# A change to a kernel

A Trainium2 kernel in raw Bass. Each change is traced through the code before it is run; then its result is given, and at the end why.

## The inputs

From the reference program:

~~~python
D_MODEL = 1024
BATCH = 1
SEQ = 512
DEPTH = 1
CTX_LEN = 256
GRID_W = 64
CONV_DIM = D_MODEL
CONV_K = 31
SSM_EXPAND = 2
SSM_INNER = SSM_EXPAND * D_MODEL
SSM_HEAD_DIM = 64
SSM_HEADS = SSM_INNER // SSM_HEAD_DIM
SSM_GROUPS = 8
SSM_HPG = SSM_HEADS // SSM_GROUPS
SSM_STATE = 128
SSM_CONV_K = 5
SSM_CHUNK = 128
SSM_GN = SSM_GROUPS * SSM_STATE
XBC_DIM = SSM_INNER + 2 * SSM_GN
D_FF = 4 * D_MODEL
N_BRANCH = 2
COL_XBC = 0
COL_DT = COL_XBC + XBC_DIM
COL_Z = COL_DT + 2 * SSM_HEADS
COL_GLU = COL_Z + SSM_INNER
COL_GATE = COL_GLU + 2 * CONV_DIM
PROJ_DIM = COL_GATE + N_BRANCH * D_MODEL
EPS = 1e-6
F32 = jnp.float32
_first_inputs = first_inputs
_narrow_inputs = first_inputs
HEAD_DIM = 64
RWKV_HEADS = 8
RWKV_WIDTH = RWKV_HEADS * HEAD_DIM
ATT_Q_HEADS = 8
ATT_KV_HEADS = 2
ATT_GROUP = ATT_Q_HEADS // ATT_KV_HEADS
ATT_WIDTH = ATT_Q_HEADS * HEAD_DIM
KV_WIDTH = ATT_KV_HEADS * HEAD_DIM
WINDOW = 128
BLOCK = 128
DECAY_LORA = 32
ICLR_LORA = 32
GATE_LORA = 96
def setup_inputs(seed=0):
    out = dict(first_inputs(seed))
    for name, value in second_inputs(seed + 1).items():
        if name != "x":
            out[name + "_2"] = value
    for name, value in third_inputs(seed + 2).items():
        if name != "x":
            out[name + "_3"] = value
    return out
def setup_inputs(seed=0):
    import zlib
    import numpy as np
    out = dict(_drawn_inputs(seed))
    spreads = {}
    factors = {'ssm_d': 8.0,
     'gm_ln_g_3': 25.981,
     'gm_ln_b_3': 28.152,
     'gm_b_s_3': 26.518,
     'fox_b_f_3': 48.616,
     'final_norm_g_3': 21.494,
     'ffn_norm_g_3': 3.256,
     'fox_w_o_3': 13.679,
     'ffn_conv_b_3': 3.16,
     'fox_w_qkvf_3': 4.993}
    for name, (base, spread) in spreads.items():
        noise = np.random.default_rng([zlib.crc32(name.encode()), seed]).standard_normal(out[name].shape)
        drawn = base * np.exp(spread * noise) if base else spread * noise
        out[name] = __import__('jax').numpy.asarray(drawn.astype(out[name].dtype))
    for name, factor in factors.items():
        out[name] = (out[name] * factor).astype(out[name].dtype)
    return out
~~~

## The kernel

This version passes the check below. Parts that the changes do not touch are left out, as marked.

~~~python
import math
from contextlib import ExitStack, contextmanager
import concourse.bass as bass
from concourse import mybir
F32 = mybir.dt.float32
F32R = mybir.dt.float32r
ALU = mybir.AluOpType
ACT = mybir.ActivationFunctionType
AX = mybir.AxisListType
P = 128
D = 1024
DB = D // P
T = 512
TC = 256
EPS = 1e-6
RING = 4
# ... lines 17 to 19 left out
        self.eng, self.sem, self.n = eng, sem, 0
        self.at = None
    def tick(self, ins):
        ins.then_inc(self.sem, 1)
        self.n += 1
        return self.n
# ... lines 26 to 34 left out
    def loop(self, iters, per):
        base = self.n
        with self.eng.Fori(0, iters) as i:
            self.at = (i, base, per)
            yield i
            assert self.n - base == per, (self.n - base, per)
        self.at = None
        self.n = base + per * iters
class Stage:
# ... lines 44 to 47 left out
    def sb_twice(self, name, shape):
        with self.nc.sbuf_tensor(f"{self.name}_{name}", shape, F32) as whole:
# ... lines 50 to 53 left out
    def sem(self, name):
        self.sems.append(self.nc.alloc_semaphore(f"{self.name}_{name}"))
        return self.sems[-1]
# ... lines 57 to 62 left out
        self.rows, self.first, self.loads = 0, {}, []
    def add(self, name, *pieces):
        n = pieces[0][1].shape[0]
        self.first[name] = self.rows
# ... lines 67 to 81 left out
def allocate_core(nc, ctx, ins):
    core = Core()
    core.nc, core.ins = nc, ins
    sb = lambda name, shape: ctx.enter_context(nc.sbuf_tensor(name, shape, F32))
    core.ident = sb("ident", [P, P])
    core.mean_of_width = sb("mean_of_width", [P, P])
    core.mean_of_head = sb("mean_of_head", [P, P])
    core.eps = sb("eps", [P, 1])
    core.resid = sb("resid", [P, DB, T])
    par = core.par = Params()
# ... lines 92 to 119 left out
    core.columns = sb("columns", [P, par.tiles * P])
    core.mod = sb("mod", [P, 6 * DB, 2])
    core.cond = sb("cond", [P, DB, 2])
    core.eps2 = sb("eps_squared", [P, 1])[:]
    core.small, core.small_used = sb("small", [P, T]), 0
    core.few = lambda n, rows=P: few_columns(core, n, rows)
    arena = core.arena = Arena(nc, "arena", ARENA)
    core.xs, core.normed, core.ssm_gate = arena.f(XS_AT, XB), arena.f(TOKENS_AT, DB), arena.f(SSM_GATE_AT, DB)
    flat = arena.f(FLATS_AT, ATT_AT - FLATS_AT).rearrange("p b t -> p (b t)")
    wide = 3 * RWB * (T + 1)
    core.shifted = flat[:, 0:wide].rearrange("p (b t) -> p b t", b=3 * RWB)
    core.lora = flat[:, wide:wide + 2 * (T + 1)].rearrange("p (b t) -> p b t", b=2)
    left = wide + 2 * (T + 1)
    core.masks = {"joins": flat[:, left:left + (1 + len(LEVELS)) * P].rearrange("p (n t) -> p n t", t=P)}
    left += (1 + len(LEVELS)) * P
    for name in ("first_join", "upper", "upto"):
        core.masks[name] = flat[:, left:left + P]
        left += P
    core.masks["window"] = arena.f(WINDOW_AT, 2).rearrange("p b (c t) -> p (b c) t", t=2 * P)
    core.att = arena.f(ATT_AT, RWB + 2)
    core.r7 = {n: arena.f(SECOND_AT + k * RWB, RWB) for k, n in enumerate(("lw", "en", "bonus", "g", "eg", "a", "kk", "kn"))}
# ... lines 141 to 145 left out
def column(core, name, k=0, n=1):
    first = core.par.first[name]
# ... lines 148 to 151 left out
SSM_HEADS = SSM_GROUPS * SSM_HPG
SSM_INNER = SSM_HEADS * SSM_P
XB = SSM_INNER // P
BB = SSM_GROUPS
CH = T // P
# ... lines 157 to 161 left out
CONV_K, SHORT_K = 31, 5
# ... lines 163 to 167 left out
def ssd_stage(core, cum_dram, xs, bc_dram, cxb_dram, dt, dta, normed, ssm_gate):
    nc, w_in = core.nc, core.ins["w_in"][0]
    st = Stage(nc, "ssd")
    H, G, R, N = SSM_HEADS, SSM_GROUPS, SSM_HPG, SSM_N
    W = R * SSM_P
    GB = W // P
# ... lines 174 to 181 left out
    over = sb("exp_chunk", [P, CH, 2 * H])
# ... lines 183 to 193 left out
    state = sb("state", [P, 2, CH, W])
# ... lines 195 to 199 left out
    ones, after, before = mix[:, 4, 0, :], mix[:, 4, 1, :], mix[:, 4, 2, :]
# ... lines 201 to 216 left out
    y_done, ys, y_turned, outs = st.sem("y_products"), st.sem("y_sums"), st.sem("y_turned"), st.sem("group_out")
# ... lines 218 to 224 left out
    with nc.Block() as block:
# ... lines 226 to 288 left out
        def _(pe):
# ... lines 290 to 317 left out
            pe.sem_inc(y_done, 8)
            pe.sem_inc(cb_done, 1)
            with pe.Fori(0, G) as g:
# ... lines 321 to 366 left out
                for c in range(CH):
# ... lines 368 to 372 left out
                    ins.then_inc(y_done, 1)
# ... lines 374 to 377 left out
                    ins.then_inc(y_done, 1)
# ... lines 379 to 386 left out
        def _(act):
# ... lines 388 to 397 left out
            with act.Fori(0, G) as g:
                act.wait_ge(weighted, g * 6 + 6)
                for k, out in enumerate((x_tm[:, 0:2, :], x_tm[:, 2:4, :], b_tm[:], xc_tm[:], bc_tm[:])):
                    act.wait_ge(turned, g * 5 + (5 + k + 1))
                    out = out.rearrange("p c w -> p (c w)")
                    act.activation(out, turn[k % 2][:, 0:out.shape[-1]], ACT.Copy).then_inc(taken, 1)
# ... lines 404 to 417 left out
                act.activation(at(ssm_gate, g), side_banks[0][:, :].unsqueeze(1), ACT.Sigmoid).then_inc(side_emptied, 1)
        @block.vector
        def _(dve):
# ... lines 421 to 433 left out
            for half in range(2):
                rows = slice(64 * half, 64 * half + 64)
# ... lines 436 to 438 left out
            with order.loop(G, 2 * (CH - 1) + 2 * CH + GB + 4) as g:
                dve.wait_ge(cb_done, g + 2)
                view = cb_bank[:, :].rearrange("p (c t) -> p c t", c=CH)
# ... lines 442 to 449 left out
                dve.tensor_copy(state[:, 1, CH - 1, :], state_bank[:, W:2 * W]).then_inc(states, 1)
                for j in range(CH - 1):
                    dve.wait_ge(states, g * 4 + (j + 1))
                    for d in range(2):
                        c = j if d == 0 else CH - 1 - j
                        decay = heads(over, c, c + 1, d, g)
                        mark = order.tick(dve.tensor_tensor(off[:, d:d + 1, :].rearrange("p c (r x) -> p c r x", r=R),
                                          state[:, d, c:c + 1, :].rearrange("p c (r x) -> p c r x", r=R), decay, ALU.mult))
                    dve.wait_ge(state_done, g * 4 + (j + 2))
                    order.wait(mark)
                    dve.tensor_tensor(state[:, 0, j + 1, :], off[:, 0, :], state_bank[:, 0:W], ALU.add)
                    dve.tensor_tensor(state[:, 1, CH - 2 - j, :], off[:, 1, :], state_bank[:, W:2 * W], ALU.add).then_inc(states, 1)
                for c in range(CH):
                    dve.wait_ge(y_done, g * 8 + (8 + 2 * c + 1))
# ... lines 464 to 469 left out
                    mark = order.tick(dve.tensor_tensor(y_tm[:, c, :], off[:, 0, :], off[:, 1, :], ALU.add))
                    dve.wait_ge(y_done, g * 8 + (8 + 2 * c + 2))
                    order.wait(mark)
                    dve.tensor_tensor(y_tm[:, c, :], y_tm[:, c, :], diag_banks[c % 2][:, 0:W], ALU.add).then_inc(ys, 1)
                dve.wait_ge(y_turned, g + 1)
                for b in range(GB):
                    x_b = at(xs, g * GB + b)
                    y_b = turn[b][:, :].unsqueeze(1)
                    mark = order.tick(dve.scalar_tensor_tensor(x_b, x_b, skip[:, bass.ds(g * GB + b, 1)], y_b, ALU.mult, ALU.add))
                dve.wait_ge(side_emptied, g * 3 + (3 + GB))
                order.wait(mark)
# ... lines 481 to 484 left out
def first_block(core, scratch):
    nc, ins, arena = core.nc, core.ins, core.arena
    flat = lambda n: arena.f(Front.DT_AT + 2 * n, 2).rearrange("p b t -> p (b t)")[0:2 * SSM_HEADS, 0:T + TC]
    dt, dta = flat(0), flat(1)
    front_blocks(core, ins["x"][0], ins["ctx"][0], scratch, dt, dta)
    with nc.sbuf_tensor("arena_first", [P, Front.RING_AT, T], F32, align_bytes=SLOT):
# ... lines 491 to 493 left out
HEAD = 64
RW = 512
RWB = RW // P
# ... lines 497 to 501 left out
KVW = 128
COL_GATE2 = COL_ATT + RW + 2 * KVW
GN_EPS = 64e-5
QH, KVH, NEG = 8, 2, -1e30
LEVELS = (2, 4, 8, 16, 32)
NH = RW // HEAD
GB2 = 2 * DB
def build_masks(core, order, masks, place):
    pool = order.eng
    rows = lambda half: slice(64 * half, 64 * half + 64)
    window, joins, first_join, upper, upto = (masks[n] for n in ("window", "joins", "first_join", "upper", "upto"))
    same, full = [place[:, 0, n * P:(n + 1) * P] for n in range(2)], place[:, 0, 2 * P:3 * P]
# ... lines 514 to 516 left out
    mark = order.tick(pool.affine_select(out=window[:, 1:CH, 0:P], in_=window[:, 1:CH, 0:P], compare_op=ALU.is_gt, fill=NEG,
                                         base=0, pattern=[[0, CH - 1], [1, P]], channel_multiplier=-1))
    order.wait(mark)
    order.then(pool.affine_select(out=window[:, :, P:2 * P], in_=window[:, :, P:2 * P], compare_op=ALU.is_ge, fill=NEG,
                                  base=0, pattern=[[0, CH], [-1, P]], channel_multiplier=1))
    order.then(pool.affine_select(out=full, in_=full, compare_op=ALU.is_ge, fill=0.0, base=0, pattern=[[1, P]], channel_multiplier=-1))
    order.then(pool.tensor_copy(same[0], core.ident[:]))
    order.then(pool.memset(upto, 0.0))
    for half in range(2):
        order.then(pool.tensor_copy(upto[rows(half), rows(half)], full[rows(half), rows(half)]))
    order.then(pool.tensor_tensor(upper, upto, core.ident[:], ALU.subtract))
    for n in range(1 + len(LEVELS)):
        m = 2 << n
        now, before = same[(n + 1) % 2], same[n % 2]
        order.then(pool.memset(now, 1.0))
        grid = now.rearrange("p (b t) -> p b t", t=m)
        order.then(pool.affine_select(out=grid, in_=grid, compare_op=ALU.is_ge, fill=0.0, base=0, pattern=[[-m, P // m], [0, m]], channel_multiplier=1))
        order.then(pool.affine_select(out=grid, in_=grid, compare_op=ALU.is_ge, fill=0.0, base=m - 1, pattern=[[m, P // m], [0, m]], channel_multiplier=-1))
# ... lines 535 to 538 left out
    order.then(pool.tensor_tensor(first_join, first_join, joins[:, 0, :], ALU.subtract))
def branch_stage(core):
    nc, ins = core.nc, core.ins
    st = Stage(nc, "branch")
    r7, masks = core.r7, core.masks
    y, y_att = r7["lw"], r7["en"]
    NH2 = NH // 2
    shifted, att, arena = core.shifted, core.att, core.arena
    flat = lambda ap: ap.rearrange("p b t -> p (b t)")
# ... lines 548 to 556 stand in the diff
    state = [arena.f(place + 13 + n, 1)[:, 0, :].rearrange("p (b t) -> p b t", b=RWB) for n in range(2)]
    sinks = core.few(QH)
# ... lines 559 to 566 stand in the diff
    k_place = shifted[:, RWB:2 * RWB, 1:T + 1].rearrange("p (x n) (h t) -> p x n h t", x=2, h=NH2)
    rb_t, rk_t = k_place[:, 0, :, :, :], k_place[:, 1, :, :, :]
    eg = r7["eg"]
    inv = eg.rearrange("p (x n) (h t) -> p x n h t", x=2, h=NH2)
    x_c = ab_t[:, 0, :, :].rearrange("p h t -> p (h t)")
    u_c = ab_t[:, 1, :, :].rearrange("p h t -> p (h t)")
    banks = st.banks(8)
    w1_bank, t_bank, spare = banks[0:2], banks[2:4], banks[4]
    score_bank, pt_bank, o_bank = banks[5], banks[6], banks[7]
    sem = st.sem
# ... lines 577 to 589 stand in the diff
    NP = 10
    N1 = 2 * len(LEVELS)
    NT = 2 + 2 * N1 - 2
    fill_bank = lambda n: (w1_bank + t_bank)[n % 4]
    wide = lambda m, n=NH2: m.unsqueeze(1).to_broadcast([P, n, P])
    heads = lambda bank: bank[:, :].rearrange("p (h t) -> p h t", h=NH2)
    def added(n, half, turned_too):
        return 2 + 4 * n + (2 if turned_too else 0) + half + 1 - (2 if n == len(LEVELS) - 1 else 0)
    with nc.Block() as block:
        @block.sync
        def _(sp):
            sp.dma_start(sinks, ins["attn_sinks_2"].to_broadcast([P, QH])).then_inc(sinks_in, 16)
        @block.gpsimd
        def _(pool):
# ... lines 604 to 611 stand in the diff
                order.then(pool.tensor_copy(over[rows(half), :, :, half:half + 1], ends))
            pool.sem_inc(pre_over, 1)
            pool.sem_inc(pre_pool, 1)
            pool.sem_inc(prods, NP)
            pool.sem_inc(scored, 4)
            pool.sem_inc(pv_done, 4)
            pool.sem_inc(x_done, 2)
# ... lines 619 to 642 stand in the diff
                    pool.tensor_tensor(joined_ab[:, n, :, :, :].rearrange("p x h t -> p (x h) t"), ab_t.rearrange("p x h t -> p (x h) t"),
                                       wide(joins[:, n + 1, :], NH), ALU.mult).then_inc(joined, 1)
        @block.tensor
        def _(pe):
            for t in range(CH):
                ins_ = pe.transpose(banks[5][:, t * P:(t + 1) * P], att[:, RWB + 1, t * P:(t + 1) * P], core.ident[:])
            ins_.then_inc(pre_pe, 1)
            for j in range(KVH):
                for half in range(2):
                    ins_ = pe.matmul(banks[6 + j][rows(half), :], core.ident[:, HEAD * j:HEAD * (j + 1)], att[:, RWB, :], start=True, stop=True)
                ins_.then_inc(pre_pe, 1)
# ... lines 654 to 664 stand in the diff
                for n in range(4):
                    ins_ = pe.transpose(pt_bank[:, n * P:(n + 1) * P], s[hp % 2][:, n // 2, n % 2 * P:(n % 2 + 1) * P], core.ident[:])
# ... lines 667 to 713 stand in the diff
                for n in range(len(LEVELS)):
                    pe.wait_ge(joined, i * len(LEVELS) + (n + 1))
                    for x in range(2):
                        pe.wait_ge(t_added, i * NT + (x + 1 if n == 0 else added(n - 1, x, False)))
                        if n == 0:
                            pe.wait_ge(masked, i * NP + NP)
                        for h in range(NH2):
                            ins_ = pe.matmul(w1_bank[x][:, h * P:(h + 1) * P], joined_ab[:, n, x, h, :], inv[:, 0, x, h, :], start=True, stop=True)
                        ins_.then_inc(w1_done, 1)
                    last = n == len(LEVELS) - 1
                    for x in range(2):
# ... lines 725 to 728 left out
                        for h in range(NH2):
                            ins_ = pe.matmul(w1_bank[x][:, h * P:(h + 1) * P], inv[:, 1, x, h, :], w1[x][:, h, :], start=True, stop=True)
                        ins_.then_inc(t_done, 1)
                    for x in range(2):
                        if last:
                            pe.wait_ge(t_added, i * NT + added(n - 1, x, True))
                        for h in range(NH2):
                            ins_ = pe.matmul(t_bank[x][:, h * P:(h + 1) * P], w1[x][:, h, :], inv[:, 1, x, h, :], start=True, stop=True)
                        ins_.then_inc(t_done, 1)
                    if n >= 1:
                        weighted_sum(i, n - 1)
                    if n <= 2:
                        scores(i, n + 1)
                def stay_busy(count):
                    for n in range(count):
                        pe.matmul(t_bank[1][:, n % 4 * P:(n % 4 + 1) * P], core.ident[:], core.resid[:, n % DB, 0:P], start=True, stop=True)
                value = lambda h: v_tm[:, h * HEAD:(h + 1) * HEAD]
                for h in range(NH):
                    x_out = w1_bank[0][:, h * HEAD:(h + 1) * HEAD]
                    pe.matmul(x_out, ak_t[:, h // NH2, h % NH2, :], value(h), start=h == 0, stop=False)
                for h in range(NH):
                    y_out = spare[rows(h % 2), h // 2 * P:(h // 2 + 1) * P]
                    pe.matmul(y_out, value(h), rk_t[:, h // NH2, h % NH2, :], start=h < 2, stop=False)
                for par in range(2):
                    p, now = rows(par), state[par]
                    if par:
                        stay_busy(7)
                    pe.wait_ge(s_ready, i * 2 + (par + 1))
                    for b in range(RWB):
                        ins_ = pe.matmul(w1_bank[0][p, b * P:(b + 1) * P], a_i[:, b, p], now[:, b, :], start=False, stop=b == RWB - 1)
                    ins_.then_inc(x_done, 1)
                    for b in range(RWB):
                        pe.matmul(spare[:, b * P + 64 * par:b * P + 64 * par + 64], now[:, b, :], r_i[:, b, p], start=False, stop=False)
                    pe.wait_ge(x_copied, i * 2 + (par + 1))
                    if par == 0:
                        pe.wait_ge(t_added, i * NT + NT)
                    pe.sem_inc(held, 1)
                    for h in range(NH):
                        ins_ = pe.matmul(w1_bank[1][p, h * HEAD:(h + 1) * HEAD], inv[p, 1, h // NH2, h % NH2, p],
                                         x_c[p, h * HEAD:(h + 1) * HEAD], start=True, stop=True)
                    ins_.then_inc(u_done, 1)
                    stay_busy(3)
                    pe.wait_ge(u_copied, i * 2 + (par + 1))
                    for b in range(RWB):
                        f = slice(b * P, (b + 1) * P)
                        pe.matmul(t_bank[0][:, f], b_tm[p, f], u_c[p, f], start=True, stop=False)
                        ins_ = pe.matmul(t_bank[0][:, f], k_tm[p, f], v_tm[p, f], start=False, stop=True)
                    ins_.then_inc(s_done, 1)
                for h in range(NH):
                    y_out = spare[rows(h % 2), h // 2 * P:(h // 2 + 1) * P]
                    ins_ = pe.matmul(y_out, u_c[:, h * HEAD:(h + 1) * HEAD], rb_t[:, h // NH2, h % NH2, :], start=False, stop=h >= NH - 2)
                ins_.then_inc(y_done, 1)
        @block.scalar
        def _(act):
            act.wait_ge(pre_pe, 1)
            act.activation(v_tm_att[:, 1:1 + CH, :], banks[5][:, :].rearrange("p (c t) -> p c t", c=CH), ACT.Copy).then_inc(pre_copy, 1)
            for j in range(KVH):
                act.wait_ge(pre_pe, 2 + j)
# ... lines 787 to 793 stand in the diff
                for n in range(len(LEVELS)):
                    for x in range(2):
                        act.wait_ge(w1_done, i * N1 + (N1 + 2 * n + x + 1))
                        act.activation(w1[x], heads(w1_bank[x]), ACT.Copy).then_inc(w1_copied, 1)
                    if n <= 3:
                        act.wait_ge(top_ready, i * 4 + (n + 1))
                        buf = n % 2
                        for half in range(2):
                            act.activation(s[buf][:, half, :], s[buf][:, half, :], ACT.Exp, bias=top[buf][:, half:half + 1],
                                           accum_out=den[buf][:, half:half + 1]).then_inc(exps, 1)
                        act.activation(sink_e[buf], sink_e[buf], ACT.Exp).then_inc(exps, 1)
                    if n >= 1:
# ... lines 806 to 812 stand in the diff
                    act.activation(x_c[p, :], w1_bank[0][p, :], ACT.Copy).then_inc(x_copied, 1)
# ... lines 814 to 825 stand in the diff
            dve.wait_ge(pre_over, 1)
            dve.sem_inc(s_masked, 1)
            dve.sem_inc(s_ready, 1)
            def softmax_top(i, hp):
# ... lines 830 to 836 stand in the diff
                order.then(dve.tensor_tensor(top[buf], top[buf], sinks[:, h:h + 2], ALU.min))
                dve.tensor_tensor(sink_e[buf], top[buf], sinks[:, h:h + 2], ALU.subtract).then_inc(top_ready, 1)
            def softmax_end(i, hp):
                buf = hp % 2
                dve.wait_ge(exps, i * 12 + (3 * hp + 3))
# ... lines 842 to 849 stand in the diff
                for x in range(2):
                    pair(x, ab_t[:, x, :, :], upper)
                for x in range(2):
                    pair(2 + x, inv[:, 0, x, :, :], first_join)
                dve.wait_ge(masked, i * NP + 4)
                for x in range(2):
                    order.tick(dve.tensor_tensor(inv[:, 1, x, :, :], ab_t[:, x, :, :], wide(joins[:, 0, :]), ALU.mult))
                order.wait(order.n)
                for x in range(2):
                    order.tick(dve.tensor_tensor(inv[:, 1, x, :, :], inv[:, 1, x, :, :], wide(core.ident[:]), ALU.add))
                order.wait(order.n)
                for x in range(2):
                    dve.tensor_tensor(inv[:, 0, x, :, :], inv[:, 0, x, :, :], wide(core.ident[:]), ALU.add).then_inc(t_added, 1)
                for n, (dst, m) in enumerate(((ak_t, upper), (rb_t, upto), (rk_t, upto))):
                    for x in range(2):
                        pair(4 + 2 * n + x, dst[:, x, :, :], m[:])
                softmax_top(i, 0)
                for n in range(len(LEVELS)):
                    last = n == len(LEVELS) - 1
                    for which, bank in ((1, t_bank),) if last else ((0, w1_bank), (1, t_bank)):
                        for x in range(2):
                            done = 4 * n + (0 if last else 2 * which) + x + 1
                            dve.wait_ge(t_done, i * (NT - 2) + done)
                            dst = inv[:, which, x, :, :]
                            dve.tensor_tensor(dst, dst, heads(bank[x]), ALU.add).then_inc(t_added, 1)
                    if n <= 3:
                        softmax_end(i, n)
                    if n <= 2:
                        softmax_top(i, n + 1)
                for par in range(2):
# ... lines 880 to 886 stand in the diff
    st.close()
E3 = 2 * D
EB3 = E3 // P
GROUPS3, GDIM = 8, 256
LN_EPS = 1e-5
F3 = 2 * D
FB3 = F3 // P
FH = 16
NEG3 = -1e30
FIRST_AT, RING_AT, WORK_AT, SECOND_AT, EXTRA_AT, NORMED_AT, ARENA = 0, 32, 44, 50, 72, 82, 98
XS_AT, TOKENS_AT, SSM_GATE_AT = 0, 16, 24
FLATS_AT, ATT_AT, WINDOW_AT, LORA_AT = 0, 17, 23, 25
class Arena:
    def __init__(self, nc, name, blocks):
        self.nc, self.name, self.blocks, self.pieces = nc, name, blocks, 0
    def piece(self, first, n, dtype):
        assert first + n <= self.blocks
        self.pieces += 1
        with ExitStack() as ctx:
            if first:
                ctx.enter_context(self.nc.sbuf_tensor(f"{self.name}_before{self.pieces}", [P, first, T], F32, align_bytes=SLOT))
            held = ctx.enter_context(self.nc.sbuf_tensor(f"{self.name}{self.pieces}", [P, n, T], dtype, align_bytes=SLOT))
        return held[:]
    def f(self, first, n):
        return self.piece(first, n, F32)
# ... lines 912 to 924 left out
class Flow:
    AHEAD = 2
    def __init__(self, st, arena, first, banks, jobs):
        per = STEP_COLS // T
        flat = lambda ap: ap.rearrange("p b t -> p (b t)")
# ... lines 930 to 962 left out
    def load(self, sp, jobs, first=0, end=None):
        for j in jobs:
            for s in range(first, end or j.steps):
# ... lines 966 to 969 left out
                kb, k0 = j.cuts[part], j.first_row[part]
                src = j.w.rearrange("(k p) n -> p k n", p=P)[:, k0:k0 + kb, group * j.cols:(group + 1) * j.cols]
                dst = self.raw[g % RING][:, 0:kb * j.cols].rearrange("p (k n) -> p k n", k=kb)
                sp.dma_start(dst, src).then_inc(self.landed[g % RING], 16)
    def split_high(self, act, q):
# ... lines 975 to 980 left out
        kb, cols = self.shape(g)
        act.activation(self.high[q % self.AHEAD][:, 0:kb * cols], self.raw[g % RING][:, 0:kb * cols], ACT.Copy).then_inc(self.high_done, 1)
    def split_low(self, dve, q):
# ... lines 984 to 987 left out
        kb, cols = self.shape(g)
        dve.tensor_tensor(self.low[g % RING][:, 0:kb * cols], self.raw[g % RING][:, 0:kb * cols],
                          self.high[q % self.AHEAD][:, 0:kb * cols].bitcast(F32), ALU.subtract).then_inc(self.low_done, 1)
    def bank(self, j, n):
        return self.banks[(j.bank0 + n) % len(self.banks)][0:j.m, 0:j.cols if j.tokens else j.widths[n % j.units]]
    def multiply(self, pe, j, after=None):
# ... lines 994 to 1025 left out
        self.core, self.arena, self.st = core, core.arena, Stage(core.nc, name)
# ... lines 1027 to 1034 left out
class Front:
    DT_AT, RING_AT, HIGH_AT, LOW_AT, CONTEXT_AT, PAD_AT, BC_AT, EV_AT, COND_AT, CXB_AT, PROD_AT = 32, 36, 48, 56, 64, 72, 84, 88, 89, 90, 94
# ... lines 1037 to 1040 left out
    def __init__(self, core, x, ctx_in, u_dram, bc_dram, cxb_dram):
        self.core, self.x, self.ctx_in, self.u_dram, self.bc_dram, self.cxb_dram = core, x, ctx_in, u_dram, bc_dram, cxb_dram
        nc, arena, ins = core.nc, core.arena, core.ins
        st = self.st = Stage(nc, "front")
        sem = st.sem
        flat = lambda ap: ap.rearrange("p b t -> p (b t)")
# ... lines 1047 to 1062 left out
        self.one, self.a_exp = core.few(1, 2 * SSM_HEADS), core.few(1, 2 * SSM_HEADS)
        self.banks = st.banks(8)
        self.ada_banks, self.mod_bank = self.banks[5:7], self.banks[7]
        self.zeroed, self.constants, self.params_in = sem("zeroed"), sem("constants"), sem("params_in")
# ... lines 1067 to 1084 left out
        one = lambda w, by, ready=None: Work(w, [lat], (DB,), P, by=by, ready=ready)
        two = lambda w, n: Work(w, [lat, con], (DB,), P, by="dve", ready=None if n else con_ready, ready_at=1, widths=(T, TC))
# ... lines 1087 to 1106 left out
    def sync(self, sp):
# ... lines 1108 to 1112 left out
        for b in range(DB):
            if b in self.POOL_B:
                sp.wait_ge(self.pool_conv, (self.POOL_B.index(b) + 1) * (CONV_K - 1))
            else:
                sp.wait_ge(self.v_conv, [c for pair in self.DVE_PAIRS for c in pair].index(b) + 1)
# ... lines 1118 to 1120 left out
        core = self.core
# ... lines 1122 to 1128 left out
        for half in range(2):
# ... lines 1130 to 1136 left out
        for half in self.halves:
            pool.memset(half, 0.0).then_inc(self.padded, 1)
        order = Order(pool, self.pool_conv)
# ... lines 1140 to 1147 left out
        core, flow, units = self.core, self.flow, self.units
        tiles = core.par.tiles
# ... lines 1150 to 1227 left out
        core, flow, units, par = self.core, self.flow, self.units, self.core.par
        order = Order(act, self.a_order)
        act.wait_ge(self.zeroed, 1)
        for tile, row, n, col, ap in par.loads:
# ... lines 1232 to 1256 left out
        context, taps, before = 0, 0, None
# ... lines 1258 to 1314 left out
        core = self.core
# ... lines 1316 to 1335 left out
        core, flow, order = self.core, self.flow, Order(act, self.dt_parts)
# ... lines 1337 to 1341 left out
        order.n = 0
        flow.wait_emptied(act, j, 1)
        order.then(act.activation(self.dta, self.dt, ACT.Abs, bias=column(core, "ssm_dt_bias")[0:H2, :]))
        order.then(act.activation(self.dta, self.dta, ACT.Exp, scale=-1.0))
# ... lines 1346 to 1348 left out
        core, flow, units = self.core, self.flow, self.units
        order = self.order = Order(dve, self.v_order)
        tiles = core.par.tiles
# ... lines 1352 to 1372 left out
        both = lambda name, k, n: column(core, name, k, n).unsqueeze(2).to_broadcast([P, n, 2])
# ... lines 1374 to 1418 left out
        core, flow, order = self.core, self.flow, self.order
        out, out_c = self.places(n)
        rows = [(out, 0, T, self.centered)] + ([(out_c, 1, TC, self.centered_c)] if out_c is not None else [])
# ... lines 1422 to 1440 left out
        core, order = self.core, self.order
# ... lines 1442 to 1485 left out
    def __init__(self, rg, name, weight, from_done, whole=False, before=None):
        self.rg, self.core, self.weight, self.from_done, self.whole, self.before = rg, rg.core, weight, from_done, whole, before
        sem = lambda what: rg.st.sem(f"{name}_{what}")
        self.high_done, self.low_done, self.squared, self.added = sem("high"), sem("low"), sem("squared"), sem("added")
        self.summed, self.rooted, self.ready = sem("summed"), sem("rooted"), sem("factor")
        self.per = 2 if before else 1
        self.sums = self.per * (DB - 1) + (1 if before else 0)
# ... lines 1493 to 1535 left out
    def root(self, act, bank, n=1, eps=None):
        act.wait_ge(self.summed, n)
        act.activation(self.rg.rms, bank[:, :], ACT.Sqrt, bias=eps or self.core.eps[:]).then_inc(self.rooted, 1)
    def root_of_tokens(self, act, bank, n, eps=None):
# ... lines 1540 to 1550 left out
        self.rg, sem = rg, lambda what: rg.st.sem(f"{name}_{what}")
        arena = rg.arena
        self.whole, self.low, self.high = arena.f(FIRST_AT, F2B), arena.r(FIRST_AT, F2B), arena.r(SECOND_AT, F2B)
        self.silu_done, self.high_done, self.low_done, self.resid_done = sem("silu"), sem("hidden_high"), sem("hidden_low"), sem("resid")
        self.order = sem("vector_order")
# ... lines 1556 to 1568 left out
        before = self.into.before
# ... lines 1570 to 1579 left out
        before = self.into.before
# ... lines 1581 to 1600 left out
        order = Order(dve, self.order)
# ... lines 1602 to 1837 left out
class ConvFfn:
    RAW, TAPS = 4, 3
# ... lines 1840 to 1966 left out
    def rows(self, half):
        return slice(self.DH * half, self.DH * half + self.DH)
# ... lines 1969 to 2961 left out
~~~

## The check

Each version is built for the chip and then run in the instruction-level simulator with its race detector on. The run must end, and the outputs must be finite and agree with the reference within bounds. A version can fail by a data race, a semaphore race, a deadlock, NaN or inf, wrong values, a read of memory that it has not written, or a refusal by the build. The simulator fills memory that was never written with NaN and refuses most reads of bytes that still belong to an earlier tile.

## Change 1, to the kernel above

~~~diff
--- before.py
+++ after.py
@@ -548,9 +548,7 @@
     place = NORMED_AT
     kd = flat(arena.f(place, 3))[:, 0:KVH * (P + T)].rearrange("p (h t) -> p h t", h=KVH)
     v_tm_att = flat(arena.f(place + 3, 2))[:, 0:(1 + CH) * KVW].rearrange("p (c w) -> p c w", c=1 + CH)
-    v_i = flat(arena.f(place + 3, 2))[:, (1 + CH) * KVW:(3 + CH) * KVW].rearrange("p (c w) -> p c w", c=2)
     window, joins, first_join, upper, upto = (masks[n] for n in ("window", "joins", "first_join", "upper", "upto"))
-    q_z = arena.f(place + 5, 2).rearrange("p x (b t) -> p x b t", b=RWB)
     s = [arena.f(place + 7 + n, 1)[:, 0, :].rearrange("p (h k) -> p h k", h=2) for n in range(2)]
     pt = [arena.f(place + 9 + n, 1)[:, 0, :].rearrange("p (n t) -> p n t", n=4) for n in range(2)]
     w1 = [arena.f(place + 11 + n, 1)[:, 0, :].rearrange("p (h t) -> p h t", h=NH2) for n in range(2)]
@@ -559,8 +557,6 @@
     top, den, sink_e = ([core.few(2) for n in range(2)] for what in range(3))
     over = core.few(RWB * 2 * CH * 2).rearrange("p (b c x) -> p b c x", b=RWB, c=2 * CH)
     place = LORA_AT
-    a_i, r_i, w_i = (arena.f(place + n, 1)[:, 0, :].rearrange("p (b t) -> p b t", b=RWB) for n in range(3))
-    b_z, k_z = (arena.f(place + 3 + 2 * n, 2).rearrange("p x (b t) -> p x b t", b=RWB) for n in range(2))
     b_tm, k_tm, v_tm = (arena.f(place + 7 + n, 1)[:, 0, :] for n in range(3))
     ab_t, ak_t = (arena.f(place + 10 + 2 * n, 2).rearrange("p x (h t) -> p x h t", h=NH2) for n in range(2))
     joined_ab = arena.f(place + 14, 2 * len(LEVELS)).rearrange("p (n x) (h t) -> p n x h t", x=2, h=NH2)
@@ -577,13 +573,12 @@
     v_order, p_order = sem("vector_order"), sem("pool_order")
     sinks_in, pre_pool, zeroed, pre_pe = sem("sinks_in"), sem("constants"), sem("zeroed"), sem("kv_products")
     pre_copy, pre_over = sem("kv_copied"), sem("state_decay_ready")
-    b_staged, a_staged, r_staged = sem("b_k_v_staged"), sem("a_staged"), sem("r_staged")
     turned, token_major = sem("factors_turned"), sem("factors_token_major")
     prods, masked, joined = sem("pair_products"), sem("pair_masked"), sem("joins_masked")
     w1_done, w1_copied, t_done, t_added = sem("join_products"), sem("join_copied"), sem("inverse_products"), sem("inverse_added")
     x_done, x_copied, u_done, u_copied = sem("rhs_products"), sem("rhs_copied"), sem("u_products"), sem("u_copied")
     s_done, s_ready, y_done, y_copied = sem("state_products"), sem("state_ready"), sem("y_products"), sem("y_copied")
-    q_staged, v_staged, scored, s_masked, top_ready = sem("q_staged"), sem("v_staged"), sem("scores_done"), sem("scores_masked"), sem("score_max_ready")
+    scored, s_masked, top_ready = sem("scores_done"), sem("scores_masked"), sem("score_max_ready")
     exps, probs, p_turned, p_copied = sem("exps"), sem("probs_ready"), sem("probs_turned_done"), sem("probs_copied")
     pv_done, o_copied, held = sem("pv_products"), sem("attention_copied"), sem("products_held")
     rows = lambda par: slice(64 * par, 64 * par + 64)
@@ -604,8 +599,7 @@
             order = Order(pool, p_order)
             order.tick(pool.memset(kd[:, :, 0:P], 0.0))
             order.tick(pool.memset(v_tm_att[:, 0:1, :], 0.0))
-            for buf in (q_z, over):
-                mark = order.tick(pool.memset(buf, 0.0))
+            mark = order.tick(pool.memset(over, 0.0))
             order.wait(mark)
             for half in range(2):
                 ends = eg[rows(half), :, :].rearrange("p b (c t) -> p b c t", t=HEAD)[:, :, :, HEAD - 1:HEAD]
@@ -619,24 +613,7 @@
             pool.sem_inc(y_done, 1)
             pool.sem_inc(w1_done, N1)
             pool.wait_ge(pre_copy, 3)
-            pool.wait_ge(zeroed, 3)
-            with pool.Fori(0, CH) as i:
-                pool.wait_ge(prods, i * NP + NP)
-                for n, (src, dst) in enumerate(((r7["a"], b_z), (r7["kn"], k_z))):
-                    for half in range(2):
-                        pool.tensor_copy(dst[rows(half), half, :, :], src[rows(half), :, bass.ds(i * P, P)]).then_inc(b_staged, 1)
-                        pool.wait_ge(b_staged, i * 5 + (2 * n + half + 1))
-                pool.tensor_copy(w_i, shifted[:, 2 * RWB:3 * RWB, bass.ds(i * P + 1, P)]).then_inc(b_staged, 1)
-                pool.wait_ge(scored, i * 4 + 4)
-                for half in range(2):
-                    pool.tensor_copy(q_z[rows(half), half, :, :], att[rows(half), 0:RWB, bass.ds(i * P, P)]).then_inc(q_staged, 1)
-                    pool.wait_ge(q_staged, i * 2 + (half + 1))
-                pool.wait_ge(pv_done, i * 4 + 4)
-                pool.tensor_copy(v_i, v_tm_att[:, bass.ds(i, 2), :]).then_inc(v_staged, 1)
-                pool.wait_ge(x_done, i * 2 + 2)
-                pool.tensor_copy(a_i, r7["kk"][:, :, bass.ds(i * P, P)]).then_inc(a_staged, 1)
-                pool.wait_ge(y_done, i + 1)
-                pool.tensor_copy(r_i, shifted[:, 0:RWB, bass.ds(i * P + 1, P)]).then_inc(r_staged, 1)
+            for i in range(CH):
                 pool.wait_ge(t_added, i * NT + 2)
                 pool.wait_ge(w1_done, i * N1 + N1)
                 for n in range(len(LEVELS)):
@@ -654,11 +631,10 @@
             pe.wait_ge(pre_copy, 3)
             pe.wait_ge(pre_pool, 1)
             def scores(i, hp):
-                pe.wait_ge(q_staged, i * 2 + 2)
                 pe.wait_ge(s_masked, i * 4 + (hp + 1))
                 for half in range(2):
-                    ins_ = pe.matmul(score_bank[:, half * 2 * P:(half + 1) * 2 * P], q_z[:, half, hp, :],
-                                     kd[:, hp // 2, bass.ds(i * P, 2 * P)], start=True, stop=True)
+                    ins_ = pe.matmul(score_bank[:, half * 2 * P:(half + 1) * 2 * P], att[rows(half), hp, i * P:(i + 1) * P],
+                                     kd[rows(half), hp // 2, i * P:(i + 2) * P], start=True, stop=True)
                 ins_.then_inc(scored, 1)
             def weighted_sum(i, hp):
                 pe.wait_ge(probs, i * 4 + (hp + 1))
@@ -667,47 +643,39 @@
                 ins_.then_inc(p_turned, 1)
                 if hp == 0:
                     pe.wait_ge(o_copied, i + 1)
-                    pe.wait_ge(v_staged, i + 1)
                 pe.wait_ge(p_copied, i * 4 + (hp + 1))
                 kv = hp // 2
                 for half in range(2):
                     for kb in range(2):
-                        ins_ = pe.matmul(o_bank[rows(half), hp * P:(hp + 1) * P], v_i[:, kb, kv * HEAD:(kv + 1) * HEAD],
+                        ins_ = pe.matmul(o_bank[rows(half), hp * P:(hp + 1) * P], v_tm_att[:, i + kb, kv * HEAD:(kv + 1) * HEAD],
                                          pt[hp % 2][:, 2 * half + kb, :], start=kb == 0, stop=kb == 1)
                 ins_.then_inc(pv_done, 1)
-            with pe.Fori(0, CH) as i:
+            pe.wait_ge(zeroed, 1)
+            for i in range(CH):
+                now_of = lambda buf, first=0: buf[:, :, first + i * P:first + (i + 1) * P]
+                a_i, b_i, k_i = now_of(r7["kk"]), now_of(r7["a"]), now_of(r7["kn"])
+                r_i, w_i = now_of(shifted[:, 0:RWB, :], 1), now_of(shifted[:, 2 * RWB:3 * RWB, :], 1)
                 def fill(n):
                     if 4 <= n < 7:
                         pe.wait_ge(token_major, i * 3 + (n - 3))
                     elif n >= 7:
                         pe.wait_ge(masked, i * NP + (n - 6))
                     return fill_bank(n)
-                pe.wait_ge(b_staged, i * 5 + 5)
                 pe.wait_ge(s_ready, i * 2 + 1)
                 pe.wait_ge(y_copied, i + 1)
-                for n, src in enumerate((b_z, k_z, w_i)):
+                for n, src in enumerate((b_i, k_i, w_i)):
                     bank = fill(n)
                     for b in range(RWB):
-                        out = bank[:, b * P:(b + 1) * P]
-                        if src is w_i:
-                            ins_ = pe.transpose(out, src[:, b, :], core.ident[:])
-                        else:
-                            for half in range(2):
-                                ins_ = pe.matmul(out, src[:, half, b, :], core.ident[:], start=half == 0, stop=half == 1)
+                        ins_ = pe.transpose(bank[:, b * P:(b + 1) * P], src[:, b, :], core.ident[:])
                     ins_.then_inc(turned, 1)
-                pe.wait_ge(a_staged, i + 1)
-                whole = lambda buf: lambda half, b: buf[:, b, :]
-                one = lambda buf: lambda half, b: buf[:, half, b, :]
+                of_head = lambda buf, head: buf[rows(head % 2), head // 2, :]
                 n = 3
-                for left, right in ((one(b_z), whole(a_i)), (whole(a_i), one(b_z)), (one(k_z), whole(a_i)),
-                                    (one(b_z), whole(r_i)), (one(k_z), whole(r_i))):
-                    if n == 9:
-                        pe.wait_ge(r_staged, i + 1)
+                for left, right in ((b_i, a_i), (a_i, b_i), (k_i, a_i), (b_i, r_i), (k_i, r_i)):
                     for x in range(2):
                         bank = fill(n)
                         for h in range(NH2):
                             head = x * NH2 + h
-                            ins_ = pe.matmul(bank[:, h * P:(h + 1) * P], left(head % 2, head // 2), right(head % 2, head // 2), start=True, stop=True)
+                            ins_ = pe.matmul(bank[:, h * P:(h + 1) * P], of_head(left, head), of_head(right, head), start=True, stop=True)
                         ins_.then_inc(prods, 1)
                         n += 1
                 scores(i, 0)
@@ -787,7 +755,7 @@
                 act.activation(kd[:, j, P:P + T], banks[6 + j][:, :], ACT.Copy).then_inc(pre_copy, 1)
             act.sem_inc(o_copied, 1)
             act.sem_inc(y_copied, 1)
-            with act.Fori(0, CH) as i:
+            for i in range(CH):
                 for n, dst in enumerate((b_tm, k_tm, v_tm)):
                     act.wait_ge(turned, i * 3 + (n + 1))
                     act.activation(dst, fill_bank(n)[:, :], ACT.Copy).then_inc(token_major, 1)
@@ -806,7 +774,7 @@
                         act.wait_ge(p_turned, i * 4 + n)
                         act.activation(pt[(n - 1) % 2].rearrange("p n t -> p (n t)"), pt_bank[:, :], ACT.Copy).then_inc(p_copied, 1)
                 act.wait_ge(pv_done, i * 4 + 8)
-                act.activation(y_att[:, :, bass.ds(i * P, P)], o_bank[:, :].rearrange("p (b t) -> p b t", b=RWB), ACT.Copy).then_inc(o_copied, 1)
+                act.activation(y_att[:, :, i * P:(i + 1) * P], o_bank[:, :].rearrange("p (b t) -> p b t", b=RWB), ACT.Copy).then_inc(o_copied, 1)
                 for par in range(2):
                     p = rows(par)
                     act.wait_ge(x_done, i * 2 + (par + 3))
@@ -814,12 +782,11 @@
                     act.wait_ge(u_done, i * 2 + (par + 1))
                     act.activation(u_c[p, :], w1_bank[1][p, :], ACT.Copy).then_inc(u_copied, 1)
                 act.wait_ge(y_done, i + 2)
-                act.activation(y[:, :, bass.ds(i * P, P)], spare[:, :].rearrange("p (b t) -> p b t", b=RWB), ACT.Copy).then_inc(y_copied, 1)
+                act.activation(y[:, :, i * P:(i + 1) * P], spare[:, :].rearrange("p (b t) -> p b t", b=RWB), ACT.Copy).then_inc(y_copied, 1)
         @block.vector
         def _(dve):
             order = Order(dve, v_order)
-            for buf in (state[0], b_z, k_z):
-                dve.memset(buf, 0.0).then_inc(zeroed, 1)
+            dve.memset(state[0], 0.0).then_inc(zeroed, 1)
             dve.wait_ge(sinks_in, 16)
             order.then(dve.tensor_scalar(sinks, sinks, -1.0, None, ALU.mult))
             dve.wait_ge(pre_pool, 1)
@@ -830,7 +797,7 @@
                 buf, h = hp % 2, 2 * hp
                 dve.wait_ge(scored, i * 4 + (4 + hp + 1))
                 view = score_bank[:, :].rearrange("p (h k) -> p h k", h=2)
-                dve.scalar_tensor_tensor(s[buf], view, HEAD ** -0.5, window[:, bass.ds(i, 1), :].to_broadcast([P, 2, 2 * P]),
+                dve.scalar_tensor_tensor(s[buf], view, HEAD ** -0.5, window[:, i:i + 1, :].to_broadcast([P, 2, 2 * P]),
                                          ALU.mult, ALU.add).then_inc(s_masked, 1)
                 dve.wait_ge(s_masked, i * 4 + (hp + 2))
                 order.then(dve.tensor_reduce(top[buf], s[buf], axis=AX.X, op=ALU.max, negate=True))
@@ -842,8 +809,7 @@
                 order.then(dve.tensor_tensor(den[buf], den[buf], sink_e[buf], ALU.add))
                 order.then(dve.reciprocal(den[buf], den[buf]))
                 dve.tensor_tensor(s[buf], s[buf], den[buf].unsqueeze(2).to_broadcast([P, 2, 2 * P]), ALU.mult).then_inc(probs, 1)
-            PER = 4 * 4 + 2 * 2 + 2
-            with order.loop(CH, PER) as i:
+            for i in range(CH):
                 def pair(n, dst, m):
                     dve.wait_ge(prods, i * NP + (NP + n + 1))
                     dve.tensor_tensor(dst, heads(fill_bank(n + 3)), wide(m), ALU.mult).then_inc(masked, 1)
@@ -880,7 +846,7 @@
                     dve.wait_ge(s_done, i * 2 + (par + 1))
                     new = state[1 - par]
                     order.then(dve.tensor_tensor(new, state[par][:], t_bank[0][:, :].rearrange("p (b v) -> p b v", b=RWB), ALU.add))
-                    decay = over[:, :, bass.ds(i * 2 + par, 1), :].rearrange("p b c x -> p b (c x)").unsqueeze(3).to_broadcast([P, RWB, 2, HEAD])
+                    decay = over[:, :, i * 2 + par:i * 2 + par + 1, :].rearrange("p b c x -> p b (c x)").unsqueeze(3).to_broadcast([P, RWB, 2, HEAD])
                     view = new.rearrange("p b (x v) -> p b x v", x=2)
                     dve.tensor_tensor(view, view, decay, ALU.mult).then_inc(s_ready, 1)
                     dve.wait_ge(s_ready, i * 2 + (par + 2))
~~~

### Trace

1. The diff, hunk by hunk.
- Hunks 1–2: the staging buffers `v_i`, `q_z`, `a_i`, `r_i`, `w_i`, `b_z`, `k_z` are removed.
- Hunk 3: semaphores `b_staged`, `a_staged`, `r_staged`, `q_staged`, `v_staged` are removed.
- Hunk 4: Pool memsets only `over`.
- Hunk 5: the Pool loop is unrolled; its copies go, with the waits on `zeroed`, `prods`, `scored`, `pv_done`, `x_done`, `y_done`.
- Hunk 6: `scores` multiplies `att[rows(half), ...]` by `kd[rows(half), ...]` into `score_bank` (banks[5]).
- Hunk 7: the PE loop is unrolled; `v_tm_att[:, i + kb, ...]` is read directly; transposes read `b_i`, `k_i`, `w_i`; the pair products use `of_head` on 64 partitions into `fill_bank(n)`; `pe.wait_ge(zeroed, 1)` is added.
- Hunks 8–10: ACT loop unrolled, static slices; `zeroed` gets one increment.
- Hunks 11–13: DVE loop unrolled, static slices of `window` and `over`.

2. Semaphore counts. `zeroed`: one increment (`dve.memset(state[0], 0.0)`), one wait for 1. `prods`: Pool pre-adds NP = 10, PE adds 5 × 2 = 10 per trip, DVE waits `i * NP + (NP + n + 1)`: 11..20 for i = 0, 21..30 for i = 1, 41..50 for i = 3. `turned`: 3 per trip. The `order` marks on DVE become absolute values of `order.n` once `order.loop` is gone; `Order.wait` and `Order.then` are left out. No count changes, so no wait becomes unreachable.

3. Indices. `kd` holds P + T = 640 columns per head; i = 3 reads `384:640`. `v_tm_att` has 1 + CH = 5 chunks; i + kb reaches 4. `shifted` blocks are T + 1 = 513 wide; `now_of(..., 1)` at i = 3 reads `385:513`. `over` has 2·CH = 8 columns; `i * 2 + par` reaches 7. Every slice is in range.

4. First writers of the moved reads. `kd[:, :, 0:P]` and `v_tm_att[:, 0:1, :]` are Pool memsets ahead of `pool.sem_inc(pre_pool, 1)`, after `order.wait(mark)`; the rest is written by ACT with `pre_copy`. PE holds `pe.wait_ge(pre_copy, 3)` and `pe.wait_ge(pre_pool, 1)` before the loop. `att`, `r7` and `shifted` come from an earlier stage whose lines are left out; the removed Pool copies read these same names.

5. Does a direct read meet a write inside the loop? `y` is `r7["lw"]` and `y_att` is `r7["en"]`, separate from `kk`, `a`, `kn`. `k_place` is `shifted[:, RWB:2 * RWB, ...]`, blocks 4..7, while `r_i` is blocks 0..3 and `w_i` blocks 8..11. `inv` is `eg`. None of the printed writes touches the newly read bytes.

6. The removed Pool waits. What remains is `joined_ab` written from `ab_t` after `t_added >= i * NT + 2` and `w1_done >= i * N1 + N1`. The second means PE finished trip i−1's reads of `joined_ab`. The first follows DVE's `masked >= i * NP + 4` and two `order.wait(order.n)`, so `ab_t` is written. ACT overwrites `ab_t` as `x_c` only after `x_done`, which follows PE's wait on `joined` reaching `i * 5 + 5`. These two waits are sufficient by themselves.

7. Did PE rely on the staging waits for other orders? `b_staged` carried `prods`, `q_staged` carried `scored`, `v_staged` carried `pv_done`, `a_staged` carried `x_done`, `r_staged` carried `y_done`: all PE's own earlier increments. The Trainium skill, "PSUM — Partial Sum Buffer", states that matmuls start and complete in program order. The readers on other engines are still covered by `s_ready`, `y_copied`, `s_masked`, `o_copied`, `token_major`, `masked`. The first transposes of trip i into `w1_bank[1]` follow `s_ready >= 2i + 1`, behind `s_done`, behind `u_copied`. Closed by that chain.

8. Values of the new products. Before, `b_z[:, half, b, :]` was zero outside `rows(half)`, so a K = 128 contraction summed only those 64 rows. `of_head` takes `buf[rows(head % 2), head // 2, :]` on both operands: the same sum. In `scores`, `kd[:, j, ...]` holds head j's keys on both halves (`banks[6 + j][rows(half), :]`), so `kd[rows(half), hp // 2, ...]` is the right key block. The transpose of `b_i[:, b, :]` equals the old sum of two half products with the identity. The arithmetic is unchanged.

9. Operand legality. Both operands of each new matmul start on the same partition, 0 or 64, with K = 64, M = 128, and the output starts at PSUM partition 0. The Trainium skill, "TensorE: Matmul & The Clock Gate", gives the row tile from the operands' start partition, at 0/32/64/96. So the start is legal, and even heads run on row tile 0, odd heads on row tile 64. The same text states that matmuls in distinct row groups run concurrently, starting a few nanoseconds apart.

10. Do two row tiles now write one bank? Trip 0, n = 3, x = 0, pair `(b_i, a_i)`: `fill(3)` returns `fill_bank(3)` = `t_bank[1]` with no wait.
- h = 0: rows 0:64, columns 0:128, partitions 0..127.
- h = 1: rows 64:128, columns 128:256, partitions 0..127.
- h = 2: rows 0:64, columns 256:384.
- h = 3: rows 64:128, columns 384:512.
No `wait_ge` stands in the `for h` loop, and the only increment is `ins_.then_inc(prods, 1)` after h = 3. All four outputs cover all four quadrants of the same 2 KiB bank. The Trainium skill, "PSUM — Partial Sum Buffer", states that different row tiles may not access one bank at the same time, that software must synchronise them, and that two such writes into one bank and quadrant raise the collision error from 4 fp32 columns upward; disjoint columns do not help. Here each writes 128 columns. Start-in-order does not separate them, since they overlap in flight. This is a PSUM bank conflict between h = 0 and h = 1.

11. How does that differ from the row-tile matmuls already in the kernel? `w1_bank[1][p, ...]` with `inv[p, ...]` and `t_bank[0][:, f]` with `b_tm[p, f]` use one `p` per `par`; between par = 0 and par = 1 stand `u_copied`, `s_ready` and `x_copied` waits. The old pair products used all 128 rows, a single tile. The alternation without a wait is new.

12. The other places. The same pattern repeats for n = 4..12 in every trip, i = 1 and i = 3 alike. `scores(i, hp)` repeats it: half 0 from rows 0:64 into `score_bank[:, 0:256]`, half 1 from rows 64:128 into `score_bank[:, 256:512]`, back to back. `weighted_sum` uses full-K operands and output partitions by half, which are column tiles on disjoint partitions and permitted.

13. Weighing. Counts, indices, first writers and values hold. The fault is the unordered pair of row-tile writes into `t_bank[1]` at trip 0, n = 3, present on every schedule, followed by the other pair products and by `score_bank`. A refusal at build time would come earlier, but no printed operand breaks a stated rule, and the Trainium skill does not say that the build checks this. The forecast is a failure by PSUM bank conflict, counted as a data race.

Verdict before the run: it fails with a data race (chance of passing: 14 in 100).

### Result

The version failed with a data race.

~~~text
PsumBankConflict: PSUM bank conflict (core 0): PE WRITE(branch_bank3) and the earlier PE WRITE(branch_bank3) both use PSUM bank 3, partitions 0-31, and nothing orders them: the earlier instruction is PE instruction #7982 and engine PE is only synchronized with PE instructions through #7969. PSUM collision: two Tensor Engine matmuls from different row tiles (stationary operands at SBUF partitions 0 and 64, tiling mode 64x128) write the same PSUM bank quadrant (partitions 0-127 and 0-127) without ordering. The PE array runs different row tiles of one tiling mode concurrently; on trn2 this is NRT error 1004 (PSUM_COLLISION) at 4 or more fp32 columns per matmul and silently wrong sums at 1-2 columns.
Prior Instruction I-15060 :  PE Matmult out=[dt.float32@branch_bank3_set:[[512, 128], [1, 128]]] in=[dt.float32@arena13_set:[[2048, 64], [1, 128]], dt.float32@arena12_set:[[2048, 64], [1, 128]]] start_tensor_calc=True stop_tensor_calc=True tile_size=(64, 128) tile_position=(0, 0) 
Current Instruction I-15061 :  PE Matmult out=[dt.float32@branch_bank3_set+128:[[512, 128], [1, 128]]] in=[dt.float32@arena13_set+131072:[[2048, 64], [1, 128]], dt.float32@arena12_set+131072:[[2048, 64], [1, 128]]] start_tensor_calc=True stop_tensor_calc=True tile_size=(64, 128) tile_position=(64, 0) 
~~~

## Trying a fix

Step 10 found this: `branch_bank3` is `t_bank[1]`, and I-15060 and I-15061 are h = 0 and h = 1 at tile positions (0, 0) and (64, 0). Each bank needs heads of one parity; `score_bank` of step 12, with no bank spare, needs a wait between halves.

~~~diff
--- before.py
+++ after.py
@@ -580,4 +580,5 @@
     s_done, s_ready, y_done, y_copied = sem("state_products"), sem("state_ready"), sem("y_products"), sem("y_copied")
     scored, s_masked, top_ready = sem("scores_done"), sem("scores_masked"), sem("score_max_ready")
+    half_scored = sem("half_scored")
     exps, probs, p_turned, p_copied = sem("exps"), sem("probs_ready"), sem("probs_turned_done"), sem("probs_copied")
     pv_done, o_copied, held = sem("pv_products"), sem("attention_copied"), sem("products_held")
@@ -636,4 +637,7 @@
                     ins_ = pe.matmul(score_bank[:, half * 2 * P:(half + 1) * 2 * P], att[rows(half), hp, i * P:(i + 1) * P],
                                      kd[rows(half), hp // 2, i * P:(i + 2) * P], start=True, stop=True)
+                    if half == 0:
+                        ins_.then_inc(half_scored, 1)
+                        pe.wait_ge(half_scored, i * 4 + (hp + 1))
                 ins_.then_inc(scored, 1)
             def weighted_sum(i, hp):
@@ -675,5 +679,5 @@
                         bank = fill(n)
                         for h in range(NH2):
-                            head = x * NH2 + h
+                            head = 2 * h + x
                             ins_ = pe.matmul(bank[:, h * P:(h + 1) * P], of_head(left, head), of_head(right, head), start=True, stop=True)
                         ins_.then_inc(prods, 1)
@@ -714,8 +718,8 @@
                 for h in range(NH):
                     x_out = w1_bank[0][:, h * HEAD:(h + 1) * HEAD]
-                    pe.matmul(x_out, ak_t[:, h // NH2, h % NH2, :], value(h), start=h == 0, stop=False)
+                    pe.matmul(x_out, ak_t[:, h % 2, h // 2, :], value(h), start=h == 0, stop=False)
                 for h in range(NH):
                     y_out = spare[rows(h % 2), h // 2 * P:(h // 2 + 1) * P]
-                    pe.matmul(y_out, value(h), rk_t[:, h // NH2, h % NH2, :], start=h < 2, stop=False)
+                    pe.matmul(y_out, value(h), rk_t[:, h % 2, h // 2, :], start=h < 2, stop=False)
                 for par in range(2):
                     p, now = rows(par), state[par]
@@ -733,5 +737,5 @@
                     pe.sem_inc(held, 1)
                     for h in range(NH):
-                        ins_ = pe.matmul(w1_bank[1][p, h * HEAD:(h + 1) * HEAD], inv[p, 1, h // NH2, h % NH2, p],
+                        ins_ = pe.matmul(w1_bank[1][p, h * HEAD:(h + 1) * HEAD], inv[p, 1, h % 2, h // 2, p],
                                          x_c[p, h * HEAD:(h + 1) * HEAD], start=True, stop=True)
                     ins_.then_inc(u_done, 1)
@@ -745,5 +749,5 @@
                 for h in range(NH):
                     y_out = spare[rows(h % 2), h // 2 * P:(h // 2 + 1) * P]
-                    ins_ = pe.matmul(y_out, u_c[:, h * HEAD:(h + 1) * HEAD], rb_t[:, h // NH2, h % NH2, :], start=False, stop=h >= NH - 2)
+                    ins_ = pe.matmul(y_out, u_c[:, h * HEAD:(h + 1) * HEAD], rb_t[:, h % 2, h // 2, :], start=False, stop=h >= NH - 2)
                 ins_.then_inc(y_done, 1)
         @block.scalar
~~~

With `head = 2 * h + x`, every pair-product bank takes one row tile, and `fill_bank` repeats after four, so the parity of a bank never changes. The four head-indexed readers follow the new order; masks and joins act alike on all heads. `half_scored` rises four times a trip, matching its waits, and `s_masked` orders successive head pairs. The risks are a missed reader in the left-out lines and a second fault behind the first; both look small. Chance of passing: 84 in 100.

The patched version passed the check.

The run confirms the regrouping and the `score_bank` wait together; the patched version was not run on a chip. The patch cures the fault. "Each bank needs heads of one parity" is too strong: waits between row tiles, as used for `score_bank`, would also order those writes.

## Why change 1 failed

The rule comes from the Trainium skill, "PSUM — Partial Sum Buffer", and from the message: matmuls from different row tiles of one tiling mode may not write one bank × quadrant without ordering, even on disjoint columns. Before the change the zero-padded `b_z`, `k_z` and `q_z` gave contractions over all 128 rows, a single tile. The fault is real on a chip: each matmul writes 128 columns, and error 1004 is raised from 4 columns upward.

The trace in hindsight. Step 10 decided it; step 9 supplied the row tiles. Step 1's "Pool memsets only `over`" is false: the memsets of `kd` and `v_tm_att` remain, as step 4 says. Step 2's "No count changes" is false for `zeroed`, which goes from 3 increments to 1, matched by `pe.wait_ge(zeroed, 1)`. Step 7's "all PE's own earlier increments" is incomplete: `b_staged` also stood behind `pool.wait_ge(zeroed, 3)`, which DVE's memsets raise; PE's own wait on `zeroed` now keeps that order for `state[0]`. Steps 2 and 4 rested on left-out lines: the `Order` methods and the earlier writers of `att`, `r7` and `shifted`. The result settles step 13's doubt: the build did not refuse the kernel. Step 12's fault in `score_bank` was never reported by a run, as the failure in bank 3 came first; the patched version orders it with `half_scored`.

To carry over. When matmul operands become slices of fewer than 128 partitions, list the operand start partition and the output bank of each neighbouring matmul. Two matmuls from different row tiles of one tiling mode must not write one bank × quadrant unordered: give them separate banks, or make the second wait for the first one's completion.
